# Transformer block with differential attention, windowed pooling and a routed expert layer

A Trainium2 kernel in raw Bass, and a series of changes to it. Each change is traced through the code, then its result is given.

The kernel computes adaptive layer norm, four heads of two-map attention, a pooling branch and a router, then sends each token to four of 32 experts in groups of at most 384 rows. DVE builds `gtab`, which holds each group's width, block count, expert, first slot row and running block total, and every engine loops over `MAX_GROUPS` with branches on those values. In a group, Pool gathers rows into `xg`, PE transposes them, runs `gate_up` and `down` and transposes back, ACT applies sigmoids and moves the down result, and DVE does the gating and scales the rows, which Pool scatter-adds into `acc_dram`. SP streams six weight slots of `ring` per group, each reloaded once the matmuls on its old contents are counted. Counting semaphores with per-group thresholds order all of this, and several start with an offset of 2, 8 or 16 so that the first group passes the same formulas.

## The inputs

The reference program's inputs, by name, type and shape:

~~~text
x: float32 [1, 1024, 1024]
c: float32 [1, 1024]
w_ada: float32 [1, 1024, 6144]
b_ada: float32 [1, 6144]
w_in: float32 [1, 1024, 2048]
lambda_q1: float32 [1, 64]
lambda_k1: float32 [1, 64]
lambda_q2: float32 [1, 64]
lambda_k2: float32 [1, 64]
subln_g: float32 [1, 128]
rel_bias: float32 [32, 4]
w_pool: float32 [1, 4, 128, 128]
b_pool: float32 [1, 4, 128]
pool_scale: float32 [1, 512]
w_out: float32 [1, 1024, 1024]
ln1_g: float32 [1, 1024]
ln1_b: float32 [1, 1024]
w_router: float32 [1, 1024, 32]
b_router: float32 [1, 32]
w_gate_up: float32 [1, 32, 1024, 2048]
b_gate_up: float32 [1, 32, 2048]
w_down: float32 [1, 32, 1024, 1024]
b_down: float32 [1, 32, 1024]
ln2_g: float32 [1, 1024]
ln2_b: float32 [1, 1024]
~~~

## The kernel

This version passes the check below. Parts that the changes do not touch are left out, as marked.

~~~python
from contextlib import ExitStack
import concourse.bass as bass
from concourse import mybir
ALU = mybir.AluOpType
ACT = mybir.ActivationFunctionType
F32 = mybir.dt.float32
BF16 = mybir.dt.bfloat16
I32 = mybir.dt.int32
U32 = mybir.dt.uint32
AX = mybir.AxisListType.X
P = 128
D = 1024
S = 1024
KT = D // P
TT = S // P
HEADS = 4
HD = 64
WINDOWS = (2, 4, 8, 16)
PAD = max(WINDOWS)
E = 32
TOPK = 4
SLOTS = 1024
GROUP = 384
WIDTHS = tuple(range(P, GROUP + 1, 32))
MAX_GROUPS = 42
STEPS_HEAD = 56
GT = 48
CHUNK = 8 * 512
ALPHA = 2.0 ** 0.25
EPS = 1e-5
LIMIT = 7.0
SIG = 1.702
LAM_INIT = 0.2
MASKED = -1.0e30
NEAR = 2 * P
REL = 3 * P
def build(nc, x, cols_in, rows_in, lnrows, rel_bias, bucket_hot, w_ada, w_head, w_u, w_pool,
          w_out, w_router, w_gu, w_dn, b_moe, out):
    bias_dram = nc.dram_tensor("bias_dram", [HEADS, REL], F32, kind="Internal").ap()
    h2_dram = nc.dram_tensor("h2_dram", [2 * S, D], F32, kind="Internal").ap()
    acc_dram = nc.dram_tensor("acc_dram", [2 * S, D], F32, kind="Internal").ap()
    slot_dram = nc.dram_tensor("slot_dram", [E * SLOTS + P, 2], I32, kind="Internal").ap()
    with ExitStack() as ctx:
        def sb(name, shape, dt=F32):
            return ctx.enter_context(nc.sbuf_tensor(name, shape, dt))
        def sem(name):
            return ctx.enter_context(nc.semaphore(name))
# ... lines 48 to 54 left out
        vecs = sb("vecs", [P, E + 4 * HD])
        ident = sb("ident", [P, P])
        tri = sb("tri", [P, P], BF16)
        ones = sb("ones", [P, P], BF16)
# ... lines 59 to 63 left out
        lamv = sb("lamv", [P, 2, HD])
        iog = sb("iog", [1, GT])
        mod = sb("mod", [P, 24])
        st = sb("st", [P, 4, 6])
# ... lines 68 to 80 left out
        dest = sb("dest", [P, TT * TOPK])
        desti = sb("desti", [P, TT * TOPK], I32)
        entry = sb("entry", [P, TT, TOPK, 2], I32)
        tokid = sb("tokid", [P, TT], I32)
        gtab = sb("gtab", [1, 7 * GT], I32)
        code_in = sb("code_in", [P, 3, 2], I32)
        code_out = sb("code_out", [P, 3, 2], I32)
        bex = sb("bex", [P, 24])
        bdg = sb("bdg", [P, 8])
        ps = ctx.enter_context(nc.psum_tensor("ps", [P, 8, 512], F32))
        def bank(b, n=1):
            return ps[:, b:b + n, :].rearrange("p b n -> p (b n)")
        X = xarea[:].rearrange("p (t d) -> p t d", t=TT)
# ... lines 94 to 118 left out
        hotr = rows[:, 1, :].rearrange("p (j e) -> p j e", e=E)
        slotpat = near[:].rearrange("p h n -> p (h n)").bitcast(I32)
        xg = xarea[:, 0:3 * D].rearrange("p (b d) -> p b d", b=3)
        ysb = xarea[:, 3 * D:6 * D].rearrange("p (b d) -> p b d", b=3)
        xT = harea[:, 0:KT * GROUP].rearrange("p (k n) -> p k n", k=KT)
        actT = harea[:, KT * GROUP:2 * KT * GROUP].rearrange("p (k n) -> p k n", k=KT)
        yT = harea[:, 6144:6144 + 2 * GROUP].rearrange("p (i n) -> p i n", i=2)
        et = xarea[:, 6 * D:6 * D + 4 * GROUP].rearrange("p (i n) -> p i n", i=4)
        eg = et[:, 0:2, :]
        eu = et[:, 2:4, :]
        es = ubuf[:].rearrange("p i n -> p (i n)")[:, 0:4 * GROUP].rearrange("p (i n) -> p i n", i=4)
        esig = es[:, 0:2, :]
        eprod = es[:, 2:4, :]
# ... lines 132 to 143 left out
        dve_step = sem("dve_step")
        act_step = sem("act_step")
        sig_ready = sem("sig_ready")
        silu_ready = sem("silu_ready")
# ... lines 148 to 208 left out
        w_loaded = [sem(f"w_loaded{i}") for i in range(6)]
        bex_loaded = sem("bex_loaded")
        eu_step = sem("eu_step")
        prod_step = sem("prod_step")
        yT_cleared = sem("yT_cleared")
        pat_step = sem("pat_step")
        gu_psum = sem("gu_psum")
        gu_read = sem("gu_read")
        g_ready = sem("g_ready")
# ... lines 218 to 221 left out
        bdg_ready = sem("bdg_ready")
        xt_psum = sem("xt_psum")
        xt_ready = sem("xt_ready")
        yt_psum = sem("yt_psum")
        y_ready = sem("y_ready")
        codes_loaded = sem("codes_loaded")
        codes_held = sem("codes_held")
        gathered = sem("gathered")
        scattered = sem("scattered")
        x_here = sem("x_here")
        y_added = sem("y_added")
        pool_waited = sem("pool_waited")
        experts_done = sem("experts_done")
        pe_left = sem("pe_left")
        acc_loaded = [sem(f"acc_loaded{i}") for i in range(2)]
        fn_ready = sem("fn_ready")
        fg_ready = sem("fg_ready")
        out_ready = sem("out_ready")
        out_stored = [sem(f"out_stored{i}") for i in range(2)]
        block = ctx.enter_context(nc.Block())
        @block.sync
        def _(sp):
# ... lines 244 to 260 left out
            sp.wait_ge(brow_stored, 16)
            band = bass.AP(bias_dram.tensor, 0, [[1, P], [REL, HEADS], [1, NEAR]])
            sp.dma_start(nearup.rearrange("p (h n) -> p h n", h=HEADS), band).then_inc(near_loaded, 16)
            with sp.Fori(1, HEADS) as h:
                sp.wait_ge(qkv_psum, 3 * h)
                sp.dma_start(ring[:, 1, 0:KT * 384],
                             w_head[bass.ds(h, 1)].rearrange("a p n -> (a p) n")).then_inc(head_loaded, 16)
            sp.wait_ge(u_psum, 4)
            sp.dma_start(ring[:, 0, :], w_out[0]).then_inc(wout_loaded, 16)
# ... lines 270 to 279 left out
            sp.wait_ge(zero_ready, 1)
            sp.dma_start(slot_dram[0:E * SLOTS, :].rearrange("(p a) c -> p (a c)", p=P), slotpat[:, 0:512]).then_inc(slots_cleared, 16)
            for t in range(TT):
                sp.wait_ge(ax_ready, t + 1)
# ... lines 284 to 291 left out
            sp.wait_ge(groups_ready, 1)
            with sp.Fori(0, MAX_GROUPS) as g:
                w = sp.value_load(gtab[0:1, bass.ds(g, 1)], min_val=0, max_val=GROUP)
                e = sp.value_load(gtab[0:1, bass.ds(g + 3 * GT, 1)], min_val=0, max_val=E - 1)
                with sp.If(w > 0):
                    for c in range(6):
                        if c < 4:
                            sp.wait_ge(gu_psum, 8 * g + 2 * c + 2)
                        else:
                            sp.wait_ge(dn_psum, 8 * g + 4 * (c - 4) + 4)
                        sp.dma_start(ring[:, c, :],
                                     (w_gu[bass.ds(e, 1), c] if c < 4 else w_dn[bass.ds(e, 1), c - 4])
                                     .rearrange("a p n -> (a p) n")).then_inc(w_loaded[c], 16)
            sp.dma_start(rows[:, 3:5, :], lnrows[5:7].partition_broadcast(P)).then_inc(rows_loaded, 16)
            sp.wait_ge(experts_done, 1)
            def load_acc(t):
                sp.dma_start(tmp[:, t % 2, :], acc_dram[t * P:(t + 1) * P, :]).then_inc(acc_loaded[t % 2], 16)
            load_acc(0)
            load_acc(1)
# ... lines 311 to 319 left out
        def _(pool):
            step = [0]
            def link(ins):
                step[0] += 1
                ins.then_inc(pool_step, 1)
                pool.wait_ge(pool_step, step[0])
            link(pool.memset(ident[:], 0.0))
            pool.affine_select(out=ident[:], in_=ident[:], compare_op=ALU.not_equal, fill=1.0, base=0,
                               pattern=[[-1, P]], channel_multiplier=1).then_inc(consts, 1)
            pool.memset(ones[:], 1.0).then_inc(consts, 1)
            link(pool.memset(code_in[:], 0))
            link(pool.memset(flip, 0.0))
            pool.affine_select(out=flip, in_=flip, compare_op=ALU.not_equal, fill=1.0, base=1 - P,
                               pattern=[[1, P]], channel_multiplier=1).then_inc(consts, 1)
            link(pool.memset(tri[:], 1.0))
            pool.affine_select(out=tri[:], in_=tri[:], compare_op=ALU.is_gt, fill=0.0, base=0,
                               pattern=[[1, P]], channel_multiplier=-1).then_inc(consts, 1)
            pool.iota(iote[:, 0, :], [[1, E]], base=0, channel_multiplier=0, allow_small_or_imprecise_dtypes=True).then_inc(consts, 1)
            pool.iota(iote[:, 1, :], [[SLOTS, E]], base=0, channel_multiplier=0, allow_small_or_imprecise_dtypes=True).then_inc(consts, 1)
            pool.iota(cnt16[:, 0, :], [[1, PAD]], base=1, channel_multiplier=0, allow_small_or_imprecise_dtypes=True).then_inc(consts, 1)
            pool.iota(tokid[:], [[P, TT]], base=0, channel_multiplier=1).then_inc(consts, 1)
            pool.iota(iog[:], [[1, GT]], base=0, channel_multiplier=0, allow_small_or_imprecise_dtypes=True).then_inc(consts, 1)
            pool.wait_ge(on_ready, 1)
            pool.iota(slotpat[:, 512:768], [[1, 256]], base=0, channel_multiplier=256).then_inc(pat_step, 1)
# ... lines 344 to 354 left out
            for j in range(TT * TOPK):
                pool.indirect_dma_start(out=slot_dram, out_offset=bass.IndirectOffsetOnAxis(ap=desti[:, j:j + 1], axis=0),
                                        in_=entry[:, j // TOPK, j % TOPK, :], in_offset=None,
                                        bounds_check=E * SLOTS - 1, oob_is_err=True).then_inc(slots_written, 16)
            pool.wait_ge(slots_written, 16 * TT * TOPK)
            pool.wait_ge(pads_stored, 16 * 8)
            pool.wait_ge(ax_stored, 16 * TT)
            pool.wait_ge(h2_stored, 16 * TT)
            pool.wait_ge(groups_ready, 1)
            def absorb():
                pool.sem_inc(pool_waited, 1)
            def gather(n, blocks, row, total):
                pool.dma_start(code_in[:, 0:blocks, :],
                               slot_dram[bass.ds(row, blocks * P), :].rearrange("(b p) c -> p b c", p=P)).then_inc(codes_loaded, 16)
                pool.wait_ge(codes_loaded, 16 * n + 16)
                pool.wait_ge(xt_psum, 8 * n + 8)
                absorb()
                for b in range(blocks):
                    pool.indirect_dma_start(out=xg[:, b, :], out_offset=None, in_=h2_dram,
                                            in_offset=bass.IndirectOffsetOnAxis(ap=code_in[:, b, 0:1], axis=0),
                                            bounds_check=2 * S - 1, oob_is_err=True).then_inc(gathered, 16)
                pool.wait_ge(gathered, 16 * total)
                pool.sem_inc(x_here, 1)
            pool.sem_inc(xt_psum, 8)
            pool.sem_inc(y_added, 1)
            nb0 = pool.value_load(gtab[0:1, 5 * GT:5 * GT + 1], min_val=0, max_val=3)
            row0 = pool.value_load(gtab[0:1, 4 * GT:4 * GT + 1], min_val=0, max_val=E * SLOTS - 2 * P)
            for blocks in (1, 2, 3):
                with pool.If(nb0 == blocks):
                    gather(0, blocks, row0, blocks)
            with pool.Fori(0, MAX_GROUPS) as g:
                w = pool.value_load(gtab[0:1, bass.ds(g, 1)], min_val=0, max_val=GROUP)
                nx = pool.value_load(gtab[0:1, bass.ds(g + 2 * GT, 1)], min_val=0, max_val=4)
                nb = pool.value_load(gtab[0:1, bass.ds(g + 5 * GT, 1)], min_val=0, max_val=3)
                total = pool.value_load(gtab[0:1, bass.ds(g + 6 * GT, 1)], min_val=1, max_val=3 * MAX_GROUPS)
                total_next = pool.value_load(gtab[0:1, bass.ds(g + 1 + 6 * GT, 1)], min_val=1, max_val=3 * MAX_GROUPS)
                row = pool.value_load(gtab[0:1, bass.ds(g + 1 + 4 * GT, 1)], min_val=0, max_val=E * SLOTS - 2 * P)
                with pool.If(w > 0):
                    pool.tensor_copy(code_out[:], code_in[:]).then_inc(codes_held, 1)
                    pool.wait_ge(codes_held, g + 1)
                    absorb()
                with pool.If(nx == 1):
                    pool.sem_inc(x_here, 1)
                for blocks in (1, 2, 3):
                    with pool.If(nx == blocks + 1):
                        gather(g + 1, blocks, row, total_next)
                for blocks in (1, 2, 3):
                    with pool.If(nb == blocks):
                        pool.wait_ge(y_ready, 8 * g + 24)
                        absorb()
                        for b in range(blocks):
                            pool.indirect_dma_start(out=acc_dram, out_offset=bass.IndirectOffsetOnAxis(ap=code_out[:, b, 0:1], axis=0),
                                                    in_=ysb[:, b, :], in_offset=None, bounds_check=2 * S - 1,
                                                    oob_is_err=True, compute_op=ALU.add).then_inc(scattered, 16)
                        pool.wait_ge(scattered, 16 * total)
                        pool.sem_inc(y_added, 1)
            pool.sem_inc(experts_done, 1)
            pool.wait_ge(rows_loaded, 32)
            for t in range(TT):
# ... lines 414 to 418 left out
        def _(pe):
            mm = nc.tensor.matmul
            tr = nc.tensor.transpose
            pe.wait_ge(small_loaded, 80)
            mm(ps[0:HEADS, 7, 0:REL], relb[:], hot, start=True, stop=True).then_inc(brow_psum, 1)
            pe.wait_ge(silu_ready, 1)
            def ada_cols(c, w, col):
                for ct in range(4):
                    for k in range(KT):
                        last = mm(ps[:, 6, col + ct:col + ct + 1], w[:, k, ct * P:(ct + 1) * P], silu[:, 0, k:k + 1],
                                  start=(k == 0), stop=(k == KT - 1))
                return last
# ... lines 431 to 438 left out
            for hf in range(2):
                pe.wait_ge(xh_ready, 4 * hf + 4)
                for k in range(KT):
# ... lines 442 to 444 left out
                    for b in range(4):
                        last = tr(ps[:, 4 + n % 2, b * P:(b + 1) * P], xh[:, 4 * hf + b, k * P:(k + 1) * P], ident[:])
                    last.then_inc(h_psum, 1)
            pe.wait_ge(h_ready, 16)
            pe.wait_ge(wu_loaded, 16)
            pe.wait_ge(near_ready, 1)
            def pool_map(g):
                pe.wait_ge(pooled_ready, g + 1)
                if g:
                    pe.wait_ge(pool_out, g)
                for hf in range(2):
                    last = mm(ps[:, 4 + hf, :], wpool[:, g, :], ubuf[:, 2, PAD + hf * 512:PAD + hf * 512 + 512], start=True, stop=True)
                last.then_inc(pool_psum, 1)
# ... lines 458 to 469 left out
            pe.wait_ge(pool_out, 4)
            with pe.Fori(0, HEADS) as h:
                pe.wait_ge(head_loaded, 16 * h + 16)
                pe.wait_ge(p_ready, 16 * h + 16)
# ... lines 474 to 487 left out
                def scores(q):
                    kend = (q + 1) * P
                    for m in range(2):
                        if q:
                            pe.wait_ge(p_ready, 16 * h + 16 + 2 * (q - 1) + m + 1)
                        for c in range(0, kend, 512):
                            n = min(512, kend - c)
                            last = mm(ps[:, 2 * m + c // 512, 0:n], qT[m * HD:(m + 1) * HD, q * P:(q + 1) * P],
                                      kT[m * HD:(m + 1) * HD, c:c + n], start=True, stop=True)
                        last.then_inc(s_psum, 1)
                def values(q):
                    pe.wait_ge(a_ready, TT * h + q + 1)
                    for c in range(q + 1):
                        last = tr(ps[:, 4 + c // 4, (c % 4) * P:(c % 4 + 1) * P], pr[:, q % 2, 0, c * P:(c + 1) * P], ident[:])
                    last.then_inc(at_psum, 1)
                    pe.wait_ge(at_ready, TT * h + TT + q + 1)
                    pe.wait_ge(o_ready, TT * h + q + 1)
                    for c in range(q + 1):
                        last = mm(ps[:, 6, 0:P], aT[:, c * P:(c + 1) * P], vv[:, c * P:(c + 1) * P], start=(c == 0), stop=(c == q))
                    last.then_inc(o_psum, 1)
# ... lines 508 to 513 left out
            for q in range(TT):
                if q >= 2:
                    pe.wait_ge(oT_ready, q - 1)
                for h in range(HEADS):
                    last = tr(ps[:, 4 + q % 2, h * P:(h + 1) * P], oall[:, q, h, :], ident[:])
                last.then_inc(oT_psum, 1)
            pe.wait_ge(silu_ready, 2)
# ... lines 521 to 533 left out
            def router(t):
                pe.wait_ge(h2_ready, t + 1)
                if t:
                    pe.wait_ge(h2T_ready, 2 * t)
                for k in range(KT):
                    last = tr(ps[:, 4 + k // 4, (k % 4) * P:(k % 4 + 1) * P], h2[:, k * P:(k + 1) * P], ident[:])
                    if k % 4 == 3:
                        last.then_inc(h2T_psum, 1)
                pe.wait_ge(h2T_ready, 2 * t + 2)
                for k in range(KT):
                    last = mm(ps[:, 6, t * E:(t + 1) * E], h2T[:, k, :], wrout[:, k, :], start=(k == 0), stop=(k == KT - 1))
                last.then_inc(log_psum, 1)
# ... lines 546 to 562 left out
                    mm(ps[:, 7, t * E:(t + 1) * E], tri[:] if u == t else ones[:], maskb[:, u, :], start=(u == 0), stop=(u == t))
            for u in range(TT):
                last = mm(ps[:, 7, TT * E:TT * E + E], ones[:], maskb[:, u, :], start=(u == 0), stop=(u == TT - 1))
            last.then_inc(rank_psum, 1)
            def turn_x(n, blocks):
                pe.wait_ge(x_here, n + 1)
                for k in range(KT):
                    if k < 2:
                        pe.wait_ge(y_ready, 8 * n + 7 + k)
                    else:
                        pe.wait_ge(xt_ready, 8 * n + k - 1)
                    for b in range(blocks):
                        last = tr(ps[:, 6 + k % 2, b * P:(b + 1) * P], xg[:, b, k * P:(k + 1) * P], ident[:])
                    last.then_inc(xt_psum, 1)
            def gate_up(g, w):
                pe.wait_ge(xt_ready, 8 * g + 8)
                for j in range(KT):
                    c, o = j // 2, (j % 2) * P
                    if j % 2 == 0:
                        pe.wait_ge(w_loaded[c], 16 * g + 16)
                    pe.wait_ge(gu_read, 8 * g + j + 1)
                    for half, b in ((0, 0), (256, 1)):
                        for k in range(KT):
                            last = mm(ps[:, 2 * (j % 2) + b, 0:w], wslot[c][:, k, half + o:half + o + P], xT[:, k, 0:w],
                                      start=(k == 0), stop=(k == KT - 1))
                    last.then_inc(gu_psum, 1)
            def down(g, w):
                blocks = (w + P - 1) // P
                def turn_y(d):
                    pe.wait_ge(yT_ready, 8 * g + 8 + d + 1)
                    if d < 2:
                        pe.wait_ge(xt_ready, 8 * g + 8 + 7 + d)
                    else:
                        pe.wait_ge(y_ready, 8 * g + 16 + d - 1)
                    for b in range(blocks):
                        last = tr(ps[:, 6 + d % 2, b * P:(b + 1) * P], yT[:, d % 2, b * P:(b + 1) * P], ident[:])
                    last.then_inc(yt_psum, 1)
                pe.wait_ge(act_ready, 8 * g + 16)
                for d in range(KT):
                    if d % 4 == 0:
                        pe.wait_ge(w_loaded[4 + d // 4], 16 * g + 16)
                    pe.wait_ge(yT_ready, 8 * g + 8 + d - 1)
                    for k in range(KT):
                        last = mm(ps[:, 4 + d % 2, 0:w], wslot[4 + d // 4][:, k, (d % 4) * P:(d % 4 + 1) * P], actT[:, k, 0:w],
                                  start=(k == 0), stop=(k == KT - 1))
                    last.then_inc(dn_psum, 1)
                    if d:
                        turn_y(d - 1)
                turn_y(KT - 1)
            pe.wait_ge(entry_ready, 1)
            pe.sem_inc(gu_psum, 8)
            pe.sem_inc(dn_psum, 8)
            pe.wait_ge(groups_ready, 1)
            nb0 = pe.value_load(gtab[0:1, 5 * GT:5 * GT + 1], min_val=0, max_val=3)
            for blocks in (1, 2, 3):
                with pe.If(nb0 == blocks):
                    turn_x(0, blocks)
            with pe.Fori(0, MAX_GROUPS) as g:
                wg = pe.value_load(gtab[0:1, bass.ds(g, 1)], min_val=0, max_val=GROUP)
                nx = pe.value_load(gtab[0:1, bass.ds(g + GT, 1)], min_val=0, max_val=3)
                def widths(ws):
                    for w in ws:
                        with pe.If(wg == w):
                            gate_up(g, w)
                            for blocks in (1, 2, 3):
                                with pe.If(nx == blocks):
                                    turn_x(g + 1, blocks)
                            down(g, w)
                    pe.sem_inc(pe_left, 1)
                with pe.If(wg < WIDTHS[3]):
                    widths(WIDTHS[0:3])
                with pe.If(wg >= WIDTHS[3]):
                    with pe.If(wg < WIDTHS[6]):
                        widths(WIDTHS[3:6])
                    with pe.If(wg >= WIDTHS[6]):
                        widths(WIDTHS[6:9])
                    pe.sem_inc(pe_left, 1)
        @block.scalar
        def _(act):
            A = nc.scalar.activation
            act.wait_ge(cols_loaded, 16)
            A(silu[:, 1, :], cols[:, 0:KT], ACT.Sigmoid).then_inc(sig_ready, 1)
            act.wait_ge(lam_prod, 1)
            A(lam[:, 2:4], lam[:, 0:2], ACT.Exp).then_inc(lam_ready, 1)
            def root(n):
                act.wait_ge(var_ready, n + 1)
                A(ln[:, 1:2], ln[:, 0:1], ACT.Sqrt).then_inc(root_ready, 1)
# ... lines 650 to 654 left out
            for n in range(16):
                act.wait_ge(h_psum, n + 1)
                A(hT[:, n % 8, (n // 8) * 512:(n // 8) * 512 + 512], ps[:, 4 + n % 2, :], ACT.Identity,
                  bias=mod[:, n % 8:n % 8 + 1], scale=mod[:, 8 + n % 8:9 + n % 8]).then_inc(h_ready, 1)
            act.sem_inc(p_ready, 16)
            act.sem_inc(at_ready, TT)
            with act.Fori(0, HEADS) as h:
                for j in range(2):
                    act.wait_ge(qkv_psum, 3 * h + j + 1)
                    A((qT, kT)[j], bank(2 * j, 2), ACT.Copy, scale=(HD ** -0.5, 1.0)[j]).then_inc(qk_ready, 1)
                act.wait_ge(qkv_psum, 3 * h + 3)
                A(vv, bank(4, 2), ACT.Copy).then_inc(v_ready, 1)
                def probs(q):
                    kend = (q + 1) * P
                    for m in range(2):
                        act.wait_ge(max_ready, 2 * (TT * h + q) + m + 1)
                        if m == 0:
                            act.wait_ge(at_psum, TT * h + q + 1)
                        A(pr[:, q % 2, m, 0:kend], bank(2 * m, 2)[:, 0:kend], ACT.Exp, bias=sm[:, m, 1:2],
                          accum_out=sm[:, m, 2:3]).then_inc(p_ready, 1)
                def evac(q):
                    act.wait_ge(at_psum, TT * h + q + 1 + 2)
                    A(aT[:, 0:(q + 1) * P], bank(4, 2)[:, 0:(q + 1) * P], ACT.Copy).then_inc(at_ready, 1)
                probs(0)
                for q in range(TT):
# ... lines 680 to 684 left out
            for t in range(TT):
# ... lines 686 to 691 left out
                if t:
                    act.wait_ge(ax_stored, 16 * t)
                A(ax, x1, ACT.Copy, scale=ALPHA).then_inc(ax_ready, 1)
                root(TT + 2 * t + 1)
                act.wait_ge(norm_ready, TT + 2 * t + 2)
                A(xn, x1, ACT.Identity, bias=ln[:, 3:4], scale=ln[:, 2:3]).then_inc(xn_ready, 1)
                for b in range(2):
                    act.wait_ge(h2T_psum, 2 * t + b + 1)
                    if t and b == 0:
                        act.wait_ge(log_psum, t)
                    A(h2T[:, 4 * b:4 * b + 4, :].rearrange("p k s -> p (k s)"), ps[:, 4 + b, :], ACT.Copy).then_inc(h2T_ready, 1)
            act.wait_ge(gexp_in, 1)
            A(topf[:], topf[:], ACT.Exp).then_inc(gexp_ready, 1)
            def sigmoids(g, w):
                for j in range(KT):
                    act.wait_ge(g_ready, 8 * g + j + 1)
                    act.wait_ge(act_ready, 8 * g + 8 + j - 1)
                    A(esig[:, j % 2, 0:w], eg[:, j % 2, 0:w], ACT.Sigmoid, scale=SIG).then_inc(esig_ready, 1)
            def move_down(g, w):
                act.wait_ge(bdg_ready, g + 1)
                for d in range(KT):
                    act.wait_ge(dn_psum, 8 * g + 8 + d + 1)
                    act.wait_ge(yt_psum, 8 * g + 8 + d - 1)
                    A(yT[:, d % 2, 0:w], ps[:, 4 + d % 2, 0:w], ACT.Identity, bias=bdg[:, d:d + 1],
                      scale=mod[:, 16 + d:17 + d]).then_inc(yT_ready, 1)
            def load_biases(e):
                act.dma_start(bex[:], b_moe[bass.ds(e, 1)].rearrange("a p n -> (a p) n")).then_inc(bex_loaded, 16)
            act.wait_ge(groups_ready, 1)
            act.wait_ge(yT_cleared, 1)
            load_biases(act.value_load(gtab[0:1, 3 * GT:3 * GT + 1], min_val=0, max_val=E - 1))
            act.sem_inc(act_ready, 8)
            act.sem_inc(yT_ready, 8)
            act.sem_inc(yt_psum, 8)
            with act.Fori(0, MAX_GROUPS) as g:
                nb = act.value_load(gtab[0:1, bass.ds(g + 5 * GT, 1)], min_val=0, max_val=3)
                en = act.value_load(gtab[0:1, bass.ds(g + 1 + 3 * GT, 1)], min_val=0, max_val=E - 1)
                for blocks in (1, 2, 3):
                    with act.If(nb == blocks):
                        sigmoids(g, blocks * P)
                        act.wait_ge(act_ready, 8 * g + 16)
                        load_biases(en)
                        move_down(g, blocks * P)
                        act.wait_ge(bex_loaded, 16 * g + 32)
                        act.sem_inc(act_step, 1)
            for t in range(TT):
                root(3 * TT + t)
                act.wait_ge(norm_ready, 3 * TT + t + 1)
                if t >= 2:
                    act.wait_ge(fg_ready, t - 1)
                A(tmp[:, 2 + t % 2, :], tmp[:, t % 2, :], ACT.Identity, bias=ln[:, 3:4], scale=ln[:, 2:3]).then_inc(fn_ready, 1)
        @block.vector
        def _(dve):
            V = nc.vector
            step = [0]
            def link(ins):
                step[0] += 1
                ins.then_inc(dve_step, 1)
                dve.wait_ge(dve_step, step[0])
# ... lines 750 to 820 left out
                def hlink(ins):
                    inner[0] += 1
                    ins.then_inc(dve_step, 1)
                    dve.wait_ge(dve_step, loop_base + inner[0] + STEPS_HEAD * h)
                def softmax_max(q):
                    kend = (q + 1) * P
                    nk = min(NEAR, kend)
                    for m in range(2):
                        dve.wait_ge(s_psum, 2 * (TT * h + q) + m + 1)
                        s = bank(2 * m, 2)
                        hlink(V.tensor_tensor(s[:, kend - nk:kend], s[:, kend - nk:kend],
                                              near[:, bass.ds(h, 1), NEAR - nk:].rearrange("p a n -> p (a n)"), ALU.add))
                        hlink(V.tensor_reduce(sm[:, m, 0:1], s[:, 0:kend], AX, ALU.max))
                        V.tensor_scalar(sm[:, m, 1:2], sm[:, m, 0:1], -1.0, None, ALU.mult).then_inc(max_ready, 1)
                def combine(q):
                    kend = (q + 1) * P
                    dve.wait_ge(p_ready, 16 * h + 16 + 2 * q + 2)
                    hlink(V.reciprocal(sm[:, :, 3:4], sm[:, :, 2:3]))
                    hlink(V.tensor_scalar(sm[:, 1, 3:4], sm[:, 1, 3:4], lam[:, 5:6], None, ALU.mult))
                    hlink(V.tensor_scalar(pr[:, q % 2, 0, 0:kend], pr[:, q % 2, 0, 0:kend], sm[:, 0, 3:4], None, ALU.mult))
                    V.scalar_tensor_tensor(out=pr[:, q % 2, 0, 0:kend], in0=pr[:, q % 2, 1, 0:kend], scalar=sm[:, 1, 3:4],
                                           in1=pr[:, q % 2, 0, 0:kend], op0=ALU.mult, op1=ALU.add).then_inc(a_ready, 1)
                def keep(q):
                    dve.wait_ge(o_psum, TT * h + q + 1)
                    V.tensor_scalar(oall[:, q, bass.ds(h, 1), :].rearrange("p a e -> p (a e)"), ps[:, 6, 0:P], 1.0, None,
                                    ALU.mult).then_inc(o_ready, 1)
# ... lines 847 to 879 left out
            V.tensor_scalar(slotpat[:, 0:512].rearrange("p (r c) -> p r c", c=2)[:, :, 0], slotpat[:, 512:768],
                            SLOTS - 1, S, ALU.bitwise_and, ALU.bitwise_or).then_inc(zero_ready, 1)
            for t in range(TT):
                dve.wait_ge(mix_psum, t + 1)
# ... lines 884 to 923 left out
            flat = rows[0:1, 2:5, :].rearrange("p a n -> p (a n)")
            le = flat[:, 0:GT * E].rearrange("p (g e) -> p g e", e=E)
            pd = flat[:, GT * E:2 * GT * E].rearrange("p (g e) -> p g e", e=E)
            small = rows[0:1, 0, :]
            cnt, ng, cum, one = (small[:, i * E:(i + 1) * E] for i in range(4))
            eg_, bef, r, ce, n, wd, nb, act_on = (small[:, 256 + i * GT:256 + (i + 1) * GT] for i in range(8))
            link(V.memset(flat, 0.0))
            link(V.memset(small, 0.0))
            link(V.tensor_copy(cnt, ps[0:1, 7, TT * E:TT * E + E]))
            link(V.memset(one, 1.0))
            for i in range(-(-S // GROUP)):
                link(V.scalar_tensor_tensor(out=ng, in0=cnt, scalar=float(GROUP * i), in1=ng, op0=ALU.is_gt, op1=ALU.add))
            link(V.tensor_tensor_scan(cum, one, ng, 0.0, ALU.mult, ALU.add))
            def over_g(v):
                return v.unsqueeze(1).to_broadcast([1, GT, E])
            def over_e(v):
                return v.unsqueeze(2).to_broadcast([1, GT, E])
            link(V.tensor_tensor(le, over_g(cum), over_e(iog[:]), ALU.is_le))
            link(V.tensor_reduce(eg_, le, AX, ALU.add))
# ... lines 943 to 947 left out
            link(V.tensor_reduce(ce, pd, AX, ALU.add))
            link(V.scalar_tensor_tensor(out=n, in0=r, scalar=-float(GROUP), in1=ce, op0=ALU.mult, op1=ALU.add))
            for i, w in enumerate(WIDTHS):
                lo = WIDTHS[i - 1] if i else 0
                link(V.tensor_scalar(act_on, n, float(lo), float(w - lo), ALU.is_gt, ALU.mult))
                link(V.tensor_tensor(wd, wd, act_on, ALU.add))
            for i in range(GROUP // P):
                link(V.scalar_tensor_tensor(out=nb, in0=n, scalar=float(P * i), in1=nb, op0=ALU.is_gt, op1=ALU.add))
            link(V.tensor_scalar(act_on, n, 0.0, None, ALU.is_gt))
            gtabf = rows[0:1, 1, 0:7 * GT]
            tab = gtabf.rearrange("p (i g) -> p i g", g=GT)
            link(V.memset(gtabf, 0.0))
            link(V.tensor_copy(tab[:, 0, :], wd))
            link(V.scalar_tensor_tensor(out=tab[:, 1, 0:GT - 1], in0=nb[:, 1:GT], scalar=1.0, in1=act_on[:, 0:GT - 1],
                                        op0=ALU.max, op1=ALU.mult))
            link(V.scalar_tensor_tensor(out=tab[:, 2, 0:GT - 1], in0=nb[:, 1:GT], scalar=1.0, in1=act_on[:, 0:GT - 1],
                                        op0=ALU.add, op1=ALU.mult))
            link(V.tensor_scalar(tab[:, 3, :], eg_, float(E - 1), None, ALU.min))
            link(V.tensor_scalar(r, r, float(GROUP), None, ALU.mult))
            link(V.scalar_tensor_tensor(out=r, in0=tab[:, 3, :], scalar=float(SLOTS), in1=r, op0=ALU.mult, op1=ALU.add))
            link(V.tensor_scalar(tab[:, 4, :], r, float(E * SLOTS - 2 * P), None, ALU.min))
            link(V.tensor_copy(tab[:, 5, :], nb))
            link(V.memset(act_on, 1.0))
            link(V.tensor_tensor_scan(tab[:, 6, :], act_on, nb, 0.0, ALU.mult, ALU.add))
            V.tensor_copy(gtab[:], gtabf).then_inc(groups_ready, 1)
            dve.wait_ge(groups_ready, 1)
            def activate(g, w):
                dve.wait_ge(bex_loaded, 16 * g + 16)
                dve.wait_ge(yT_ready, 8 * g + 8)
                V.tensor_tensor(bdg[:], bex[:, 16:24], mod[:, 16:24], ALU.mult).then_inc(bdg_ready, 1)
                def finish(j):
                    dve.wait_ge(esig_ready, 8 * g + j + 1)
                    V.tensor_tensor(actT[:, j, 0:w], eprod[:, j % 2, 0:w], esig[:, j % 2, 0:w], ALU.mult).then_inc(act_ready, 1)
                for j in range(KT):
                    dve.wait_ge(gu_psum, 8 * g + 8 + j + 1)
                    V.tensor_scalar(eg[:, j % 2, 0:w], ps[:, 2 * (j % 2), 0:w], bex[:, j:j + 1], LIMIT,
                                    ALU.add, ALU.min).then_inc(g_ready, 1)
                    V.tensor_scalar(eu[:, j % 2, 0:w], ps[:, 2 * (j % 2) + 1, 0:w], bex[:, 8 + j:9 + j], LIMIT,
                                    ALU.add, ALU.min).then_inc(gu_read, 1)
                    dve.wait_ge(gu_read, 8 * g + 2 + j + 1)
                    V.tensor_scalar(eu[:, j % 2, 0:w], eu[:, j % 2, 0:w], -LIMIT, 1.0, ALU.max, ALU.add).then_inc(eu_step, 1)
                    if j == 0:
                        dve.wait_ge(dn_psum, 8 * g + 8)
                    else:
                        finish(j - 1)
                    dve.wait_ge(eu_step, 8 * g + j + 1)
                    V.tensor_tensor(eprod[:, j % 2, 0:w], eg[:, j % 2, 0:w], eu[:, j % 2, 0:w], ALU.mult).then_inc(prod_step, 1)
                    dve.wait_ge(prod_step, 8 * g + j + 1)
                finish(KT - 1)
            def move_x(n, blocks):
                dve.wait_ge(gu_psum, 8 * n + 8)
                for k in range(KT):
                    dve.wait_ge(xt_psum, 8 * n + 8 + k + 1)
                    V.tensor_copy(xT[:, k, 0:blocks * P], ps[:, 6 + k % 2, 0:blocks * P]).then_inc(xt_ready, 1)
            def results(g, blocks):
                dve.wait_ge(codes_held, g + 1)
                dve.wait_ge(y_added, g + 1)
                for d in range(KT):
                    dve.wait_ge(yt_psum, 8 * g + 8 + d + 1)
                    V.tensor_tensor(ysb[:, 0:blocks, d * P:(d + 1) * P],
                                    ps[:, 6 + d % 2, 0:blocks * P].rearrange("p (b n) -> p b n", n=P),
                                    code_out[:, 0:blocks, 1:2].bitcast(F32).to_broadcast([P, blocks, P]), ALU.mult).then_inc(y_ready, 1)
            dve.sem_inc(gu_read, 2)
            dve.sem_inc(y_ready, 16)
            nb0 = dve.value_load(gtab[0:1, 5 * GT:5 * GT + 1], min_val=0, max_val=3)
            for blocks in (1, 2, 3):
                with dve.If(nb0 == blocks):
                    move_x(0, blocks)
            with dve.Fori(0, MAX_GROUPS) as g:
                nb = dve.value_load(gtab[0:1, bass.ds(g + 5 * GT, 1)], min_val=0, max_val=3)
                nx = dve.value_load(gtab[0:1, bass.ds(g + GT, 1)], min_val=0, max_val=3)
                for blocks in (1, 2, 3):
                    with dve.If(nb == blocks):
                        activate(g, blocks * P)
                for blocks in (1, 2, 3):
                    with dve.If(nx == blocks):
                        move_x(g + 1, blocks)
                for blocks in (1, 2, 3):
                    with dve.If(nb == blocks):
                        results(g, blocks)
            dve.wait_ge(rows_loaded, 32)
            for t in range(TT):
                dve.wait_ge(acc_loaded[t % 2], 16 * (t // 2 + 1))
                stats(tmp[:, t % 2, :], 3 * TT + t, (fn_ready, t) if t else None)
                dve.wait_ge(fg_ready, t + 1)
# ... lines 1033 to 1035 left out
def buckets():
    import math
    import numpy as np
    rel = np.arange(REL) - (NEAR - 1)
    n = np.abs(rel)
    large = 8 + (np.log(np.maximum(n, 1).astype(np.float32) / np.float32(8)) / np.float32(math.log(16.0))
                 * np.float32(8)).astype(np.int32)
    bucket = (rel > 0) * 16 + np.where(n < 8, n, np.minimum(large, 15))
    hot = np.zeros((32, REL), np.float32)
    hot[bucket, np.arange(REL)] = 1.0
    return hot
def kernel(**inputs):
# ... lines 1048 to 1051 left out
    def columns(v):
        return v.reshape(-1, P).T
    def tiles(w, n):
        k, m = w.shape
        return w.reshape(k // P, P, m // n, n).transpose(2, 1, 0, 3).reshape(m // n, P, k // P * n)
# ... lines 1057 to 1083 left out
    args = [nc.dram_tensor(k, v.shape, mybir.dt.from_np(v.dtype), kind="ExternalInput").ap() for k, v in arrays.items()]
    out = nc.dram_tensor("out_0_dram", (1, S, D), F32, kind="ExternalOutput").ap()
# ... lines 1086 to 1089 left out
~~~

## The check

Each version is built for the chip and then run in the instruction-level simulator with its race detector on. The run must end, and the outputs must be finite and agree with the reference within bounds. A version can fail by a data race (a PSUM bank conflict among them), a semaphore race, a deadlock, NaN or inf, wrong values, a read of memory that it has not written, or a refusal by the build. The simulator fills memory that was never written with NaN and refuses most reads of bytes that still belong to an earlier tile.

## Change 1, to the kernel above

~~~diff
--- before.py
+++ after.py
@@ -232,8 +232,12 @@
         y_added = sem("y_added")
         pool_waited = sem("pool_waited")
         experts_done = sem("experts_done")
+        sp_waited = sem("sp_waited")
         pe_left = sem("pe_left")
-        acc_loaded = [sem(f"acc_loaded{i}") for i in range(2)]
+        acc_loaded = [sem(f"acc_loaded{i}") for i in range(TT // 2)]
+        fvar_ready = sem("fvar_ready")
+        froot_ready = sem("froot_ready")
+        fnorm_ready = sem("fnorm_ready")
         fn_ready = sem("fn_ready")
         fg_ready = sem("fg_ready")
         out_ready = sem("out_ready")
@@ -295,6 +299,9 @@
                 e = sp.value_load(gtab[0:1, bass.ds(g + 3 * GT, 1)], min_val=0, max_val=E - 1)
                 with sp.If(w > 0):
                     for c in range(6):
+                        if c == 1:
+                            sp.wait_ge(x_here, g + 1)
+                            sp.sem_inc(sp_waited, 1)
                         if c < 4:
                             sp.wait_ge(gu_psum, 8 * g + 2 * c + 2)
                         else:
~~~

The change makes SP wait for x_here at g + 1, then raise the new sp_waited, before it loads ring slot 1 of each group, enlarges acc_loaded to TT // 2 semaphores and declares three more. Two things are to be checked: whether x_here reaches g + 1 without needing a weight load that SP still holds back, and whether load_acc and its waiter still agree on acc_loaded's indices and counts.

`x_here` rises by one per group on Pool: the gather before the loop brings it to 1, and trip g, through `gather(g + 1, blocks, row, total_next)` or the `nx == 1` branch, to g + 2. SP at group g thus waits for gather(g), in Pool's trip g - 1. That gather needs `xt_psum` at 8 * g + 8, from turn_x(g - 1), which PE runs after gate_up(g - 2). Pool's preceding trip needs results(g - 2), hence down(g - 2). SP has already issued all six loads of groups g - 2 and g - 1. At g = 0 the 8 comes from `pool.sem_inc(xt_psum, 8)`. No held load stands in this chain.

`load_acc(t)` adds 16 to `acc_loaded[t % 2]`, and DVE waits with `dve.wait_ge(acc_loaded[t % 2], 16 * (t // 2 + 1))`. Of the four entries t % 2 still picks 0 or 1 on both sides. Eight tiles give four loads per semaphore, 64 in all, and the waits for t = 6 and 7 ask for 64. The diff adds no wait on `sp_waited` or on the three other new semaphores, so they hold nothing back.

Verdict: it passes the check.

Result: the version passed the check.

## Change 2, to the kernel above

~~~diff
--- before.py
+++ after.py
@@ -21,7 +21,7 @@
 TOPK = 4
 SLOTS = 1024
 GROUP = 384
-WIDTHS = tuple(range(P, GROUP + 1, 32))
+WIDTHS = (64, 128, 192, 256, 320, 384)
 MAX_GROUPS = 42
 STEPS_HEAD = 56
 GT = 48
@@ -232,7 +232,6 @@
         y_added = sem("y_added")
         pool_waited = sem("pool_waited")
         experts_done = sem("experts_done")
-        pe_left = sem("pe_left")
         acc_loaded = [sem(f"acc_loaded{i}") for i in range(2)]
         fn_ready = sem("fn_ready")
         fg_ready = sem("fg_ready")
@@ -327,7 +326,6 @@
             pool.affine_select(out=ident[:], in_=ident[:], compare_op=ALU.not_equal, fill=1.0, base=0,
                                pattern=[[-1, P]], channel_multiplier=1).then_inc(consts, 1)
             pool.memset(ones[:], 1.0).then_inc(consts, 1)
-            link(pool.memset(code_in[:], 0))
             link(pool.memset(flip, 0.0))
             pool.affine_select(out=flip, in_=flip, compare_op=ALU.not_equal, fill=1.0, base=1 - P,
                                pattern=[[1, P]], channel_multiplier=1).then_inc(consts, 1)
@@ -620,23 +618,15 @@
             with pe.Fori(0, MAX_GROUPS) as g:
                 wg = pe.value_load(gtab[0:1, bass.ds(g, 1)], min_val=0, max_val=GROUP)
                 nx = pe.value_load(gtab[0:1, bass.ds(g + GT, 1)], min_val=0, max_val=3)
-                def widths(ws):
-                    for w in ws:
-                        with pe.If(wg == w):
-                            gate_up(g, w)
-                            for blocks in (1, 2, 3):
-                                with pe.If(nx == blocks):
-                                    turn_x(g + 1, blocks)
-                            down(g, w)
-                    pe.sem_inc(pe_left, 1)
-                with pe.If(wg < WIDTHS[3]):
-                    widths(WIDTHS[0:3])
-                with pe.If(wg >= WIDTHS[3]):
-                    with pe.If(wg < WIDTHS[6]):
-                        widths(WIDTHS[3:6])
-                    with pe.If(wg >= WIDTHS[6]):
-                        widths(WIDTHS[6:9])
-                    pe.sem_inc(pe_left, 1)
+                for w in WIDTHS:
+                    with pe.If(wg == w):
+                        gate_up(g, w)
+                for blocks in (1, 2, 3):
+                    with pe.If(nx == blocks):
+                        turn_x(g + 1, blocks)
+                for w in WIDTHS:
+                    with pe.If(wg == w):
+                        down(g, w)
         @block.scalar
         def _(act):
             A = nc.scalar.activation
@@ -702,6 +692,11 @@
                     A(h2T[:, 4 * b:4 * b + 4, :].rearrange("p k s -> p (k s)"), ps[:, 4 + b, :], ACT.Copy).then_inc(h2T_ready, 1)
             act.wait_ge(gexp_in, 1)
             A(topf[:], topf[:], ACT.Exp).then_inc(gexp_ready, 1)
+            def move_x(n, blocks):
+                act.wait_ge(gu_psum, 8 * n + 8)
+                for k in range(KT):
+                    act.wait_ge(xt_psum, 8 * n + 8 + k + 1)
+                    A(xT[:, k, 0:blocks * P], ps[:, 6 + k % 2, 0:blocks * P], ACT.Copy).then_inc(xt_ready, 1)
             def sigmoids(g, w):
                 for j in range(KT):
                     act.wait_ge(g_ready, 8 * g + j + 1)
@@ -722,17 +717,25 @@
             act.sem_inc(act_ready, 8)
             act.sem_inc(yT_ready, 8)
             act.sem_inc(yt_psum, 8)
+            nb0 = act.value_load(gtab[0:1, 5 * GT:5 * GT + 1], min_val=0, max_val=3)
+            for blocks in (1, 2, 3):
+                with act.If(nb0 == blocks):
+                    move_x(0, blocks)
             with act.Fori(0, MAX_GROUPS) as g:
-                nb = act.value_load(gtab[0:1, bass.ds(g + 5 * GT, 1)], min_val=0, max_val=3)
+                wg = act.value_load(gtab[0:1, bass.ds(g, 1)], min_val=0, max_val=GROUP)
+                nx = act.value_load(gtab[0:1, bass.ds(g + GT, 1)], min_val=0, max_val=3)
                 en = act.value_load(gtab[0:1, bass.ds(g + 1 + 3 * GT, 1)], min_val=0, max_val=E - 1)
+                for w in WIDTHS:
+                    with act.If(wg == w):
+                        sigmoids(g, w)
                 for blocks in (1, 2, 3):
-                    with act.If(nb == blocks):
-                        sigmoids(g, blocks * P)
+                    with act.If(nx == blocks):
                         act.wait_ge(act_ready, 8 * g + 16)
                         load_biases(en)
-                        move_down(g, blocks * P)
-                        act.wait_ge(bex_loaded, 16 * g + 32)
-                        act.sem_inc(act_step, 1)
+                        move_x(g + 1, blocks)
+                for w in WIDTHS:
+                    with act.If(wg == w):
+                        move_down(g, w)
             for t in range(TT):
                 root(3 * TT + t)
                 act.wait_ge(norm_ready, 3 * TT + t + 1)
@@ -994,11 +997,6 @@
                     V.tensor_tensor(eprod[:, j % 2, 0:w], eg[:, j % 2, 0:w], eu[:, j % 2, 0:w], ALU.mult).then_inc(prod_step, 1)
                     dve.wait_ge(prod_step, 8 * g + j + 1)
                 finish(KT - 1)
-            def move_x(n, blocks):
-                dve.wait_ge(gu_psum, 8 * n + 8)
-                for k in range(KT):
-                    dve.wait_ge(xt_psum, 8 * n + 8 + k + 1)
-                    V.tensor_copy(xT[:, k, 0:blocks * P], ps[:, 6 + k % 2, 0:blocks * P]).then_inc(xt_ready, 1)
             def results(g, blocks):
                 dve.wait_ge(codes_held, g + 1)
                 dve.wait_ge(y_added, g + 1)
@@ -1009,19 +1007,12 @@
                                     code_out[:, 0:blocks, 1:2].bitcast(F32).to_broadcast([P, blocks, P]), ALU.mult).then_inc(y_ready, 1)
             dve.sem_inc(gu_read, 2)
             dve.sem_inc(y_ready, 16)
-            nb0 = dve.value_load(gtab[0:1, 5 * GT:5 * GT + 1], min_val=0, max_val=3)
-            for blocks in (1, 2, 3):
-                with dve.If(nb0 == blocks):
-                    move_x(0, blocks)
             with dve.Fori(0, MAX_GROUPS) as g:
+                wg = dve.value_load(gtab[0:1, bass.ds(g, 1)], min_val=0, max_val=GROUP)
                 nb = dve.value_load(gtab[0:1, bass.ds(g + 5 * GT, 1)], min_val=0, max_val=3)
-                nx = dve.value_load(gtab[0:1, bass.ds(g + GT, 1)], min_val=0, max_val=3)
-                for blocks in (1, 2, 3):
-                    with dve.If(nb == blocks):
-                        activate(g, blocks * P)
-                for blocks in (1, 2, 3):
-                    with dve.If(nx == blocks):
-                        move_x(g + 1, blocks)
+                for w in WIDTHS:
+                    with dve.If(wg == w):
+                        activate(g, w)
                 for blocks in (1, 2, 3):
                     with dve.If(nb == blocks):
                         results(g, blocks)
~~~

The change moves move_x from DVE to ACT, runs PE, ACT and DVE on six widths, and drops pe_left, the memset of code_in and ACT's closing wait on bex_loaded. Two things are to be checked: whether each load into bex is ordered against its readers and the next load, and whether every element of code_in that the copy into code_out reads has been written.

`load_biases(en)` follows `act.wait_ge(act_ready, 8 * g + 16)`, the eighth `finish` of group g, which DVE reaches after its reads of `bex[:, j:j + 1]` and `bex[:, 8 + j:9 + j]`. DVE entered that group through `dve.wait_ge(bex_loaded, 16 * g + 16)`, so the previous load had landed. Readers and successive loads are ordered. The last active group's load is a second fault: it lifts `bex_loaded` 16 above activate's last wait, and nothing is ordered after it at the program's end.

`code_in` is `[P, 3, 2]`. `gather` writes `code_in[:, 0:blocks, :]`, while `pool.tensor_copy(code_out[:], code_in[:])` reads all three blocks, and the deleted memset was what covered the rest. 4096 pairs over 32 experts average 128 rows. With at most 256 rows in group 0, gather(0) fills one or two blocks, and the copy in trip 0 reads the third unwritten, long before the program's end. Scatter and `results` use only the first `blocks` blocks of `code_out`, so a chip would copy stale words without harm; the simulator's rule is what breaks.

Verdict: it reads memory that it has not written, or goes out of bounds.

Result: the version read memory that it had not written, or went out of bounds.

~~~text
RuntimeError: Attempt to read data for sbuf tensor code_in (id: 44) accessed memory that's partially uninitialized
~~~

## Change 3, to the kernel above

~~~diff
--- before.py
+++ after.py
@@ -21,7 +21,7 @@
 TOPK = 4
 SLOTS = 1024
 GROUP = 384
-WIDTHS = tuple(range(P, GROUP + 1, 32))
+WIDTHS = (64, 128, 192, 256, 320, 384)
 MAX_GROUPS = 42
 STEPS_HEAD = 56
 GT = 48
@@ -232,7 +232,6 @@
         y_added = sem("y_added")
         pool_waited = sem("pool_waited")
         experts_done = sem("experts_done")
-        pe_left = sem("pe_left")
         acc_loaded = [sem(f"acc_loaded{i}") for i in range(2)]
         fn_ready = sem("fn_ready")
         fg_ready = sem("fg_ready")
@@ -620,23 +619,15 @@
             with pe.Fori(0, MAX_GROUPS) as g:
                 wg = pe.value_load(gtab[0:1, bass.ds(g, 1)], min_val=0, max_val=GROUP)
                 nx = pe.value_load(gtab[0:1, bass.ds(g + GT, 1)], min_val=0, max_val=3)
-                def widths(ws):
-                    for w in ws:
-                        with pe.If(wg == w):
-                            gate_up(g, w)
-                            for blocks in (1, 2, 3):
-                                with pe.If(nx == blocks):
-                                    turn_x(g + 1, blocks)
-                            down(g, w)
-                    pe.sem_inc(pe_left, 1)
-                with pe.If(wg < WIDTHS[3]):
-                    widths(WIDTHS[0:3])
-                with pe.If(wg >= WIDTHS[3]):
-                    with pe.If(wg < WIDTHS[6]):
-                        widths(WIDTHS[3:6])
-                    with pe.If(wg >= WIDTHS[6]):
-                        widths(WIDTHS[6:9])
-                    pe.sem_inc(pe_left, 1)
+                for w in WIDTHS:
+                    with pe.If(wg == w):
+                        gate_up(g, w)
+                for blocks in (1, 2, 3):
+                    with pe.If(nx == blocks):
+                        turn_x(g + 1, blocks)
+                for w in WIDTHS:
+                    with pe.If(wg == w):
+                        down(g, w)
         @block.scalar
         def _(act):
             A = nc.scalar.activation
@@ -702,6 +693,11 @@
                     A(h2T[:, 4 * b:4 * b + 4, :].rearrange("p k s -> p (k s)"), ps[:, 4 + b, :], ACT.Copy).then_inc(h2T_ready, 1)
             act.wait_ge(gexp_in, 1)
             A(topf[:], topf[:], ACT.Exp).then_inc(gexp_ready, 1)
+            def move_x(n, blocks):
+                act.wait_ge(gu_psum, 8 * n + 8)
+                for k in range(KT):
+                    act.wait_ge(xt_psum, 8 * n + 8 + k + 1)
+                    A(xT[:, k, 0:blocks * P], ps[:, 6 + k % 2, 0:blocks * P], ACT.Copy).then_inc(xt_ready, 1)
             def sigmoids(g, w):
                 for j in range(KT):
                     act.wait_ge(g_ready, 8 * g + j + 1)
@@ -722,15 +718,25 @@
             act.sem_inc(act_ready, 8)
             act.sem_inc(yT_ready, 8)
             act.sem_inc(yt_psum, 8)
+            nb0 = act.value_load(gtab[0:1, 5 * GT:5 * GT + 1], min_val=0, max_val=3)
+            for blocks in (1, 2, 3):
+                with act.If(nb0 == blocks):
+                    move_x(0, blocks)
             with act.Fori(0, MAX_GROUPS) as g:
-                nb = act.value_load(gtab[0:1, bass.ds(g + 5 * GT, 1)], min_val=0, max_val=3)
+                wg = act.value_load(gtab[0:1, bass.ds(g, 1)], min_val=0, max_val=GROUP)
+                nx = act.value_load(gtab[0:1, bass.ds(g + GT, 1)], min_val=0, max_val=3)
                 en = act.value_load(gtab[0:1, bass.ds(g + 1 + 3 * GT, 1)], min_val=0, max_val=E - 1)
+                for w in WIDTHS:
+                    with act.If(wg == w):
+                        sigmoids(g, w)
                 for blocks in (1, 2, 3):
-                    with act.If(nb == blocks):
-                        sigmoids(g, blocks * P)
+                    with act.If(nx == blocks):
                         act.wait_ge(act_ready, 8 * g + 16)
                         load_biases(en)
-                        move_down(g, blocks * P)
+                        move_x(g + 1, blocks)
+                for w in WIDTHS:
+                    with act.If(wg == w):
+                        move_down(g, w)
                         act.wait_ge(bex_loaded, 16 * g + 32)
                         act.sem_inc(act_step, 1)
             for t in range(TT):
@@ -1009,19 +1015,12 @@
                                     code_out[:, 0:blocks, 1:2].bitcast(F32).to_broadcast([P, blocks, P]), ALU.mult).then_inc(y_ready, 1)
             dve.sem_inc(gu_read, 2)
             dve.sem_inc(y_ready, 16)
-            nb0 = dve.value_load(gtab[0:1, 5 * GT:5 * GT + 1], min_val=0, max_val=3)
-            for blocks in (1, 2, 3):
-                with dve.If(nb0 == blocks):
-                    move_x(0, blocks)
             with dve.Fori(0, MAX_GROUPS) as g:
+                wg = dve.value_load(gtab[0:1, bass.ds(g, 1)], min_val=0, max_val=GROUP)
                 nb = dve.value_load(gtab[0:1, bass.ds(g + 5 * GT, 1)], min_val=0, max_val=3)
-                nx = dve.value_load(gtab[0:1, bass.ds(g + GT, 1)], min_val=0, max_val=3)
-                for blocks in (1, 2, 3):
-                    with dve.If(nb == blocks):
-                        activate(g, blocks * P)
-                for blocks in (1, 2, 3):
-                    with dve.If(nx == blocks):
-                        move_x(g + 1, blocks)
+                for w in WIDTHS:
+                    with dve.If(wg == w):
+                        activate(g, w)
                 for blocks in (1, 2, 3):
                     with dve.If(nb == blocks):
                         results(g, blocks)
~~~

The change replaces WIDTHS by six widths, flattens PE's branches, moves move_x from DVE to ACT ahead of move_down, and runs activate, sigmoids and move_down at the group's width. Two things are to be checked: whether ACT's new order leaves no cycle of waits with PE, DVE and Pool, and whether the columns of yT past w that turn_y reads hold written, finite values.

ACT's `move_x(g + 1, blocks)` follows `act_ready` at 8 * g + 16, which needs gate_up(g), sigmoids(g) and otherwise only earlier work, down(g - 1), move_down(g - 1), results(g - 1) and group g's bias load among it. It then takes `gu_psum` at 8 * g + 16 and `xt_psum` from turn_x(g + 1), which PE runs before `down(g, w)`. turn_x(g + 1) needs `x_here` at g + 2, raised in Pool's trip g ahead of that trip's wait on `y_ready`, and `y_ready` up to 8 * g + 16, the end of results(g - 1), and from round 2 on move_x's copy of two rounds before. Then down(g) feeds move_down(g); turn_y's `xt_ready` waits, 8 * g + 15 and 8 * g + 16, were met by move_x(g + 1). Every edge leads to earlier work, so no circle closes.

`down` writes and `move_down` moves columns 0:w, while `turn_y` reads whole 128-column blocks of `yT`. ACT passes `act.wait_ge(yT_cleared, 1)` before any move_down (the clear itself is in a line left out), so columns past w hold the cleared values or an earlier group's finite ones. By the Trainium skill's "TensorE: Matmul & The Clock Gate", a transpose is `in.T @ identity`: column i reaches only row i. `wd` is the smallest width not below `n`, so those rows are padding.

Verdict: it passes the check.

Result: the version passed the check.

## Change 4, to the kernel above

~~~diff
--- before.py
+++ after.py
@@ -23,6 +23,7 @@
 GROUP = 384
 WIDTHS = tuple(range(P, GROUP + 1, 32))
 MAX_GROUPS = 42
+X_PER_BANK = {1: 4, 2: 2, 3: 1}
 STEPS_HEAD = 56
 GT = 48
 CHUNK = 8 * 512
@@ -84,6 +85,7 @@
         tokid = sb("tokid", [P, TT], I32)
         gtab = sb("gtab", [1, 7 * GT], I32)
         code_in = sb("code_in", [P, 3, 2], I32)
+        code_mid = sb("code_mid", [P, 3, 2], I32)
         code_out = sb("code_out", [P, 3, 2], I32)
         bex = sb("bex", [P, 24])
         bdg = sb("bdg", [P, 8])
@@ -226,6 +228,7 @@
         y_ready = sem("y_ready")
         codes_loaded = sem("codes_loaded")
         codes_held = sem("codes_held")
+        codes_moved = sem("codes_moved")
         gathered = sem("gathered")
         scattered = sem("scattered")
         x_here = sem("x_here")
@@ -387,17 +390,20 @@
                 nx = pool.value_load(gtab[0:1, bass.ds(g + 2 * GT, 1)], min_val=0, max_val=4)
                 nb = pool.value_load(gtab[0:1, bass.ds(g + 5 * GT, 1)], min_val=0, max_val=3)
                 total = pool.value_load(gtab[0:1, bass.ds(g + 6 * GT, 1)], min_val=1, max_val=3 * MAX_GROUPS)
-                total_next = pool.value_load(gtab[0:1, bass.ds(g + 1 + 6 * GT, 1)], min_val=1, max_val=3 * MAX_GROUPS)
-                row = pool.value_load(gtab[0:1, bass.ds(g + 1 + 4 * GT, 1)], min_val=0, max_val=E * SLOTS - 2 * P)
+                total_next = pool.value_load(gtab[0:1, bass.ds(g + 2 + 6 * GT, 1)], min_val=1, max_val=3 * MAX_GROUPS)
+                row = pool.value_load(gtab[0:1, bass.ds(g + 2 + 4 * GT, 1)], min_val=0, max_val=E * SLOTS - 2 * P)
                 with pool.If(w > 0):
-                    pool.tensor_copy(code_out[:], code_in[:]).then_inc(codes_held, 1)
+                    pool.tensor_copy(code_out[:], code_mid[:]).then_inc(codes_held, 1)
                     pool.wait_ge(codes_held, g + 1)
+                    absorb()
+                    pool.tensor_copy(code_mid[:], code_in[:]).then_inc(codes_moved, 1)
+                    pool.wait_ge(codes_moved, g + 1)
                     absorb()
                 with pool.If(nx == 1):
                     pool.sem_inc(x_here, 1)
                 for blocks in (1, 2, 3):
                     with pool.If(nx == blocks + 1):
-                        gather(g + 1, blocks, row, total_next)
+                        gather(g + 2, blocks, row, total_next)
                 for blocks in (1, 2, 3):
                     with pool.If(nb == blocks):
                         pool.wait_ge(y_ready, 8 * g + 24)
@@ -566,14 +572,17 @@
             last.then_inc(rank_psum, 1)
             def turn_x(n, blocks):
                 pe.wait_ge(x_here, n + 1)
-                for k in range(KT):
-                    if k < 2:
-                        pe.wait_ge(y_ready, 8 * n + 7 + k)
+                per = X_PER_BANK[blocks]
+                for r in range(KT // per):
+                    if r < 2:
+                        pe.wait_ge(y_ready, 8 * n + 7 + r)
                     else:
-                        pe.wait_ge(xt_ready, 8 * n + k - 1)
-                    for b in range(blocks):
-                        last = tr(ps[:, 6 + k % 2, b * P:(b + 1) * P], xg[:, b, k * P:(k + 1) * P], ident[:])
-                    last.then_inc(xt_psum, 1)
+                        pe.wait_ge(xt_ready, 8 * n + (r - 1) * per)
+                    for i in range(per):
+                        for b in range(blocks):
+                            o = (i * blocks + b) * P
+                            last = tr(ps[:, 6 + r % 2, o:o + P], xg[:, b, (r * per + i) * P:(r * per + i + 1) * P], ident[:])
+                    last.then_inc(xt_psum, per)
             def gate_up(g, w):
                 pe.wait_ge(xt_ready, 8 * g + 8)
                 for j in range(KT):
@@ -960,7 +969,7 @@
             link(V.tensor_copy(tab[:, 0, :], wd))
             link(V.scalar_tensor_tensor(out=tab[:, 1, 0:GT - 1], in0=nb[:, 1:GT], scalar=1.0, in1=act_on[:, 0:GT - 1],
                                         op0=ALU.max, op1=ALU.mult))
-            link(V.scalar_tensor_tensor(out=tab[:, 2, 0:GT - 1], in0=nb[:, 1:GT], scalar=1.0, in1=act_on[:, 0:GT - 1],
+            link(V.scalar_tensor_tensor(out=tab[:, 2, 0:GT - 2], in0=nb[:, 2:GT], scalar=1.0, in1=act_on[:, 0:GT - 2],
                                         op0=ALU.add, op1=ALU.mult))
             link(V.tensor_scalar(tab[:, 3, :], eg_, float(E - 1), None, ALU.min))
             link(V.tensor_scalar(r, r, float(GROUP), None, ALU.mult))
@@ -996,9 +1005,11 @@
                 finish(KT - 1)
             def move_x(n, blocks):
                 dve.wait_ge(gu_psum, 8 * n + 8)
-                for k in range(KT):
-                    dve.wait_ge(xt_psum, 8 * n + 8 + k + 1)
-                    V.tensor_copy(xT[:, k, 0:blocks * P], ps[:, 6 + k % 2, 0:blocks * P]).then_inc(xt_ready, 1)
+                per = X_PER_BANK[blocks]
+                for r in range(KT // per):
+                    dve.wait_ge(xt_psum, 8 * n + 8 + (r + 1) * per)
+                    V.tensor_copy(xT[:, r * per:(r + 1) * per, 0:blocks * P],
+                                  ps[:, 6 + r % 2, 0:per * blocks * P].rearrange("p (i n) -> p i n", i=per)).then_inc(xt_ready, per)
             def results(g, blocks):
                 dve.wait_ge(codes_held, g + 1)
                 dve.wait_ge(y_added, g + 1)
~~~

The change gathers two groups ahead in Pool's loop through a new code_mid and packs several transposed blocks per PSUM bank in turn_x and move_x. Two things are to be checked: whether turn_y's xt_ready thresholds still guard banks 6 and 7 when increments come per at a time, and whether every group is gathered once, with its codes in code_mid when copied to code_out.

move_x(g + 1) raises `xt_ready` from 8 * g + 8 to 8 * g + 16. With per = 4 it stops at 12 and 16 above 8 * g, with per = 2 at 10, 12, 14 and 16, with per = 1 at every count. `turn_y` asks 8 * g + 15 for bank 6 and 8 * g + 16 for bank 7. For per above 1 both pass only when every round is copied; for per = 1 bank 6's last round gives 15. Both banks stay guarded.

Before the loop Pool's one gather is `gather(0, blocks, row0, blocks)`, which fills `code_in`. 4096 pairs in groups of at most 384 make at least 11 groups, so w > 0 at g = 0. That branch opens with `pool.tensor_copy(code_out[:], code_mid[:])`. The one writer that the diff gives the new buffer, `pool.tensor_copy(code_mid[:], code_in[:])`, comes after the wait on `codes_held`. Trip 0 therefore reads `code_mid` wholly unwritten.

Group 1 is also never gathered: gather(2) waits for `codes_loaded` at 48 with two loads, 32, issued. That wait stands later in the same trip, so the read is met first.

Verdict: it reads memory that it has not written, or goes out of bounds.

Result: the version read memory that it had not written, or went out of bounds.

~~~text
RuntimeError: Attempt to read data for sbuf tensor code_mid (id: 45) accessed memory that's uninitialized
~~~
